# A change to a kernel

A Trainium2 kernel in raw Bass. Each change is traced through the code before it is run; then its result is given, and at the end why.

## The inputs

From the reference program:

~~~python
D_MODEL = 1024
BATCH = 1
SEQ = 128
DEPTH = 1
DEC_BATCH = 1
DEC_SEQ = 512
PAST_LEN = 128
GRID_W = 64
MLSTM_WIDTH = 1024
MLSTM_HEADS = 4
MLSTM_HEAD_DIM = MLSTM_WIDTH // MLSTM_HEADS
MLSTM_CHUNK = 64
S5_WIDTH = 512
S5_GROUP = 16
S5_GROUPS = S5_WIDTH // S5_GROUP
S5_STATE = 64
N_EXPERTS = 16
EXPERT_FF = 1536
CAPACITY_FACTOR = 2
N_DIRS = 2
N_MOD = 6
EPS = 1e-6
IN_SPLITS = [MLSTM_WIDTH, 2 * MLSTM_WIDTH, 3 * MLSTM_WIDTH, 4 * MLSTM_WIDTH,
             4 * MLSTM_WIDTH + 4 * MLSTM_HEADS,
             4 * MLSTM_WIDTH + 4 * MLSTM_HEADS + S5_WIDTH,
             4 * MLSTM_WIDTH + 4 * MLSTM_HEADS + S5_WIDTH + D_MODEL]
IN_COLS = 4 * MLSTM_WIDTH + 4 * MLSTM_HEADS + S5_WIDTH + 2 * D_MODEL
kernel_name = "hybrid_mlstm_s5_ec_diffusion_step"
~~~

The reference program's inputs, by name, type and shape:

~~~text
x_prompt: float32 [1, 128, 1024]
x_sample: float32 [1, 512, 1024]
state_mlstm_C: float32 [1, 1, 2, 4, 256, 256]
state_mlstm_n: float32 [1, 1, 2, 4, 256]
state_mlstm_m: float32 [1, 1, 2, 4]
state_s5_re: float32 [1, 1, 2, 32, 64]
state_s5_im: float32 [1, 1, 2, 32, 64]
c: float32 [1, 1024]
c_ctx: float32 [1024]
w_ada: float32 [1, 1024, 6144]
b_ada: float32 [1, 6144]
norm_mix: float32 [1, 1024]
norm_ffn: float32 [1, 1024]
w_in: float32 [1, 1024, 6672]
b_gate: float32 [1, 4, 4]
head_norm: float32 [1, 4, 256]
s5_a_re: float32 [1, 2, 32, 64]
s5_a_im: float32 [1, 2, 32, 64]
s5_log_dt: float32 [1, 2, 32]
s5_b_re: float32 [1, 32, 64, 16]
s5_b_im: float32 [1, 32, 64, 16]
s5_c_re: float32 [1, 2, 32, 16, 64]
s5_c_im: float32 [1, 2, 32, 16, 64]
s5_d: float32 [1, 512]
w_glu: float32 [1, 512, 512]
b_glu: float32 [1, 512]
w_pA: float32 [1, 1024, 1024]
w_pB: float32 [1, 512, 1024]
w_out: float32 [1, 1024, 1024]
w_router: float32 [1, 1024, 16]
b_router: float32 [1, 16]
w_e1: float32 [1, 16, 1024, 1536]
w_e3: float32 [1, 16, 1024, 1536]
w_e2: float32 [1, 16, 1536, 1024]
norm_final: float32 [1024]
~~~

## The kernel

This version passes the check below. Parts that the changes do not touch are left out, as marked.

~~~python
from contextlib import ExitStack
import numpy as np
import concourse.bass as bass
from concourse import mybir
F32 = mybir.dt.float32
F32R = mybir.dt.float32r
U32 = mybir.dt.uint32
I32 = mybir.dt.int32
ALU = mybir.AluOpType
ACT = mybir.ActivationFunctionType
AX = mybir.AxisListType
P = 128
# ... lines 13 to 18 left out
H, DH = 4, 256
# ... lines 20 to 49 left out
        self.eng, self.sem, self.n = eng, sem, 0
# ... lines 51 to 54 left out
def program(nc, ar, out):
    with ExitStack() as ctx:
# ... lines 57 to 59 left out
        def sem(name):
            if name not in sems:
                sems[name] = ctx.enter_context(nc.semaphore(name))
            return sems[name]
# ... lines 64 to 106 left out
        NU = 16
        NU_S5 = 13
        NCH = 4 * H + 2
        UNITS = 18
        def chunk_end(c):
            return UNITS * (c // 4) + ((4, 8, 13, 18)[c % 4] if c < 4 * H else (4, 6)[c - 4 * H])
# ... lines 113 to 146 left out
        landed, before, per_slot, last_in = [], [], [0] * (NSLOT + 1), [None] * (NSLOT + 1)
# ... lines 148 to 215 left out
        def act_gate(act, u, banks, stage):
            act.wait_ge(sem("gate_done"), u + 1)
            if u >= 2:
                act.wait_ge(sem(f"gate_out{u % 2}"), 16 * (u // 2))
            act.activation(stage[:, 0:LAT], PS[banks[0]][:, :], ACT.Sigmoid)
            act.activation(stage[:, LAT:TOK], PS[banks[1]][:, 0:CTX], ACT.Sigmoid).then_inc(sem("gate_sig"), 1)
        def store_gate(pool, u, stage):
            pool.wait_ge(sem("gate_sig"), u + 1)
            pool.dma_start(ar["gates"][u], stage).then_inc(sem(f"gate_out{u % 2}"), 16)
            if u % 2 and u // 2 + 2 < (NU_S5 + 1) // 2:
# ... lines 226 to 591 left out
        with ExitStack() as st:
# ... lines 593 to 627 left out
            def _(pool):
                for u in range(NU_S5):
                    store_gate(pool, u, gstage[u % 2])
            @block.tensor
            def _(pe):
                gates = iter(range(NU_S5))
# ... lines 634 to 686 left out
                def gate():
                    pe_gate(pe, next(gates), (4, 5))
# ... lines 689 to 728 left out
            def _(act):
                gates = iter(range(NU_S5))
                def gate():
                    u = next(gates)
# ... lines 733 to 835 left out
                        dve.wait_ge(sem("rows_turned"), 1)
                        c4 = PS[7][:, 0:NT * 24].rearrange("p (t x h) -> p t x h", t=NT, x=6)
                        dve.tensor_copy(colT[:, 0:4], c4[:, 0:4])
                        dve.tensor_copy(colT[:, 4, 0:2], c4[:, 4, 0:2])
                        dve.tensor_copy(colT[:, 4, 4:6], c4[:, 4, 4:6]).then_inc(sem("cols_taken"), 1)
                    dve.wait_ge(sem("lags_copied"), 4 * q + 4)
                    k0 = Kt[:, :, (L - 1) * GC:L * GC]
                    dve.tensor_tensor(k0, k0, kd[:], ALU.add).then_inc(sem("lags_ready"), 1)
                    if q + 1 < NQ:
                        coefficients_in(dve, v, q + 1)
                    dve.wait_ge(sem("v_copied"), 4 * q + 4)
                    dve.tensor_tensor(tz[:, 0], V[:, 0], Et[:, 0], ALU.mult)
                    dve.tensor_tensor(tz[:, 1], V[:, 1], Et[:, 1], ALU.mult)
                    dve.tensor_tensor(tz[:, 2], V[:, 1], Et[:, 0], ALU.mult)
                    v(dve.tensor_tensor(tz[:, 3], V[:, 0], Et[:, 1], ALU.mult))
                    dve.tensor_tensor(V[:, 0], tz[:, 0], tz[:, 1], ALU.add)
                    v(dve.tensor_tensor(V[:, 1], tz[:, 2], tz[:, 3], ALU.subtract))
                    for r in range(2):
                        v(dve.tensor_tensor_scan(Z[:, r].rearrange("p g n -> p (g n)"),
                                                 rt[:].rearrange("p g n -> p (g n)"),
                                                 V[:, r].rearrange("p g n -> p (g n)"), 0.0, ALU.mult, ALU.add))
                    dve.tensor_tensor(tz[:, 0], Z[:, 0], Et[:, 0], ALU.mult)
                    dve.tensor_tensor(tz[:, 1], Z[:, 1], Et[:, 1], ALU.mult)
                    dve.tensor_tensor(tz[:, 2], Z[:, 1], Et[:, 0], ALU.mult)
                    v(dve.tensor_tensor(tz[:, 3], Z[:, 0], Et[:, 1], ALU.mult))
                    dve.tensor_tensor(V[:, 0], tz[:, 0], tz[:, 1], ALU.subtract)
                    v(dve.tensor_tensor(V[:, 1], tz[:, 2], tz[:, 3], ALU.add))
                    dve.tensor_copy(xfin[:, :, g], V[:, :, :, NS_ - 1]).then_inc(sem("xfin_ready"), 1)
                    if q:
                        dve.wait_ge(sem("s5_y_done"), 2 * q)
                    else:
                        dve.wait_ge(sem("u_out1"), 32)
                    for r in range(2):
                        dve.tensor_copy(Xp[F, r, :, 0:JL], V[F, r, :, 0:JL])
                        dve.tensor_copy(Xp[F, r, :, JL:J], V[F, r, :, JL + 1:NS_ - 1])
                        dve.tensor_copy(Xp[B, r, :, 0:JL], V[B, r, :, 0:JL][:, :, ::-1])
                        ins = dve.tensor_copy(Xp[B, r, :, JL:J], V[B, r, :, JL + 1:NS_ - 1][:, :, ::-1])
                    ins.then_inc(sem("xp_copied"), 1)
                    dve_ada(dve, 4 + 2 * q, 7)
                    if q + 1 < NQ:
                        coefficients_out(dve, v, q + 1, 0)
                        coefficients_out(dve, v, q + 1, 1)
                dve_ada(dve, 11, 7)
        s5.close()
        haT = spare[:, 0:KD * TOK].rearrange("p (k t) -> p k t", k=KD)
        with ExitStack() as st:
            qk = sb("qk", [P, 2, 4, TOK], F32, st)
            vt = sb("vt", [P, 2, NT, DH + 1], F32, st)
            og = sb("og", [P, 2, NT, DH], F32, st)
            PW = LAT * 5 // 2 + CTX
            Pm = sb("Pm", [P, 2, PW], F32, st)
            negMd = sq
            Qs = rsb[:, 0:2 * (DH + 1)].rearrange("p (b n) -> p b n", b=2)
            nd = sb("nd", [P, 2, DH + 1], F32, st)
            rr = sb("rr", [P, 2], F32, st)
            hacc = sb("hacc", [P, NT, DH], F32, st)
            junk = sb("junk", [P, DH], F32, st)
            ssq = sb("ssq", [P, NT], F32, st)
            rs5 = sb("rs5", [P, NT], F32, st)
            C0 = sb("C0", [P, 4, DH + 1], F32, st)
            wk = sb("wk", [P, 2], F32, st)
            kw = spare[:, KD * TOK:KD * TOK + 2 * DH].rearrange("p (d n) -> p d n", d=2)
            Co = sb("Co", [P, 4, DH + 1], F32, st)
            selH = spare[0:H, KD * TOK + 2 * DH:KD * TOK + 2 * DH + H * P].rearrange("p (h n) -> p h n", h=H)
            zT = Pm[:].rearrange("p d n -> p (d n)")[:, 0:4 * TOK].rearrange("p (m t) -> p m t", m=4)
            wgl = qk[:, 1].rearrange("p m t -> p (m t)")[:, 0:4 * SW].rearrange("p (k n) -> p k n", k=4)
            sg = vt[:, 1].rearrange("p t n -> p (t n)")[:, 0:2 * TOK].rearrange("p (b t) -> p b t", b=2)
            block = st.enter_context(nc.Block())
            Cn = ar["Cn"].rearrange("d h (k p) n -> h d p k n", p=P)
            Cout = out["Cn"].rearrange("d h (k p) n -> h d p k n", p=P)
            OFF = {0: [0, 512, 896, 1152], 1: [0, 128, 384, 768]}
            @block.sync
            def _(sp):
                sp.dma_start(wgl.rearrange("p k n -> p (k n)"), ar["w_glu"]).then_inc(sem("wglu_in"), 16)
                load_weights(sp, CH_H + 2)
                for h in range(H):
                    if h:
                        load_weights(sp, CH_H + 2 * h + 3)
                        sp.wait_ge(sem("pv_done"), 10 * h)
                    for d in range(2):
# ... lines 916 to 931 stand in the diff
                    if u >= 3:
                        pe.wait_ge(sem("proj_copied"), u - 2)
                def turn_z(b):
                    if b >= 4:
                        pe.wait_ge(sem("z_in"), b - 3)
                    for i in range(4):
                        mm = pe.transpose(PS[4 + b % 4][:, i * J:(i + 1) * J],
                                          zC[:, 4 * (b % 2) + i, (b // 2) * P:(b // 2 + 1) * P], ident[0:J, 0:J])
                    mm.then_inc(sem("z_turned"), 1)
                def glu(m):
                    if m == 0:
                        pe.wait_ge(sem("wglu_in"), 16)
                        pe.wait_ge(sem("z_in"), 8)
                    if m >= 2:
                        pe.wait_ge(sem("glu_sig"), m - 1)
                    for k in range(4):
                        w = wgl[:, k, m * P:(m + 1) * P]
                        pe.matmul(PS[4 + m % 2][:, :], w, zT[:, k, 0:LAT], start=(k == 0), stop=(k == 3))
                        mm = pe.matmul(PS[6 + m % 2][:, 0:CTX], w, zT[:, k, LAT:TOK], start=(k == 0), stop=(k == 3))
                    mm.then_inc(sem("glu_done"), 1)
                def project_features(c, u):
                    pe.wait_ge(sem("w_low_ready"), c + 1)
                    high, low = chunk_high(c), chunk_low(c)
                    for m in range(high.shape[2] // P):
                        for x in range(2):
                            bank_free(u)
                            t = slice(x * TH, (x + 1) * TH)
                            n = slice(m * P, (m + 1) * P)
                            for k in range(KD):
                                pe.matmul(PS[u % 3][:, 0:TH], high[:, k, n], h_high[:, k, t], start=(k == 0), stop=False)
                                pe.matmul(PS[u % 3][:, 0:TH], high[:, k, n], h_low[:, k, t], start=False, stop=False)
                                mm = pe.matmul(PS[u % 3][:, 0:TH], low[:, k, n], h_high[:, k, t], start=False,
                                               stop=(k == 7))
                            mm.then_inc(sem("units_done"), 1)
                            u += 1
                def project_tokens(c, u):
                    pe.wait_ge(sem("w_low_ready"), c + 1)
                    high, low = chunk_high(c), chunk_low(c)
                    for t in range(NT):
                        bank_free(u)
                        tt = slice(t * P, (t + 1) * P)
                        for k in range(KD):
                            pe.matmul(PS[u % 3][:, 0:DH], h_high[:, k, tt], high[:, k, :], start=(k == 0), stop=False)
                            pe.matmul(PS[u % 3][:, 0:DH], h_high[:, k, tt], low[:, k, :], start=False, stop=False)
                            mm = pe.matmul(PS[u % 3][:, 0:DH], h_low[:, k, tt], high[:, k, :], start=False,
                                           stop=(k == 7))
                        mm.then_inc(sem("units_done"), 1)
                        u += 1
                def proj_qk(h):
                    project_features(4 * h, UNITS * h)
                    project_features(4 * h + 1, UNITS * h + 4)
                def proj_vo(h):
                    project_tokens(4 * h + 2, UNITS * h + 8)
                    project_tokens(4 * h + 3, UNITS * h + 13)
                def scores(h):
                    b = h % 2
                    if h:
                        pe.wait_ge(sem("co_ready"), 4 * h)
                        pe.wait_ge(sem("ha_ready"), 3 * h)
                    else:
                        pe.wait_ge(sem("sel_ready"), 1)
                        pe.wait_ge(sem("glu_sig"), 4)
                    for d in range(2):
                        pe.matmul(PS[3 + d][:, :], selH[:, h, :], negM[:, d, 0:LAT], start=True, stop=True)
                        mm = pe.matmul(PS[5][:, d * P:(d + 1) * P], selH[:, h, :], negM[:, d, LAT:TOK], start=True,
                                       stop=True)
                    mm.then_inc(sem("m_spread"), 1)
                    pe.wait_ge(sem("proj_copied"), UNITS * h + 8)
                    for s in range(NT):
                        if s == 4:
                            pe.wait_ge(sem("negmd_ready"), h + 1)
                        if 2 <= s < 4:
                            pe.wait_ge(sem("p_ready"), NT * h + s - 1)
                        for k in range(2):
                            if s < 4:
                                mm = pe.matmul(PS[6 + s % 2][:, :], qk[:, b, 2 + k, s * P:(s + 1) * P],
                                               qk[:, b, k, 0:LAT], start=(k == 0), stop=(k == 1))
                            else:
                                mm = pe.matmul(PS[5][:, 2 * P:3 * P], qk[:, b, 2 + k, LAT:TOK],
                                               qk[:, b, k, LAT:TOK], start=(k == 0), stop=(k == 1))
                        mm.then_inc(sem("scores_done"), 1)
                def values(h):
                    b = h % 2
                    pe.wait_ge(sem("p_ready"), NT * (h + 1))
                    pe.wait_ge(sem("proj_copied"), UNITS * h + 13)
# ... lines 1017 to 1019 left out
                    for n in range(10):
# ... lines 1021 to 1023 left out
                        if t < 4:
                            for k in range(2):
                                pe.matmul(PS[6 + d][:, 0:DH + 1], qk[:, b, k, t * P:(t + 1) * P],
# ... lines 1027 to 1038 left out
                def turn(h):
                    b = h % 2
                    pe.wait_ge(sem("proj_copied"), UNITS * (h + 1) + (16 if h + 1 < H else 4))
                    for k in range(2):
                        mm = pe.transpose(PS[0][:, k * P:(k + 1) * P], qk[:, b, 2 + k, LAT:TOK], ident)
# ... lines 1044 to 1053 left out
                    for n in range(4):
                        d, k = n // 2, n % 2
                        if n >= 2:
                            pe.wait_ge(sem("co_ready"), 4 * h + n - 1)
# ... lines 1058 to 1066 left out
                for h in range(H):
# ... lines 1068 to 1070 left out
                    else:
                        project_features(4 * H, UNITS * H)
# ... lines 1073 to 1075 left out
                    else:
                        project_features(4 * H + 1, UNITS * H + 4)
                    turn(h)
            @block.scalar
            def _(act):
# ... lines 1081 to 1095 left out
                def out_qk(h):
                    for j in range(8):
                        m, t = j // 2, slice(j % 2 * TH, (j % 2 + 1) * TH)
                        u = UNITS * h + j
                        act.wait_ge(sem("units_done"), u + 1)
                        act.activation(qk[:, h % 2, m, t], PS[u % 3][:, 0:TH], ACT.Copy,
                                       scale=DH ** -0.5 if m < 2 else 1.0).then_inc(sem("proj_copied"), 1)
                        if j % 4 == 0:
                            round_weights(4 * h + j // 4 + 1)
                def out_vo(h):
                    for j in range(2 * NT):
                        u = UNITS * h + 8 + j
                        act.wait_ge(sem("units_done"), u + 1)
                        if j < NT:
                            act.activation(vt[:, h % 2, j, 0:DH], PS[u % 3][:, 0:DH],
                                           ACT.Copy).then_inc(sem("proj_copied"), 1)
                        else:
                            act.activation(og[:, h % 2, j - NT, :], PS[u % 3][:, 0:DH],
                                           ACT.Sigmoid).then_inc(sem("proj_copied"), 1)
                        if j % NT == 0:
                            round_weights(4 * h + j // NT + 3)
                def out_gate(first, last):
                    for j in range(first, last):
                        u = UNITS * H + j
                        act.wait_ge(sem("units_done"), u + 1)
                        act.activation(qk[:, 0, j // 2, j % 2 * TH:(j % 2 + 1) * TH], PS[u % 3][:, 0:TH],
                                       ACT.Sigmoid).then_inc(sem("proj_copied"), 1)
# ... lines 1123 to 1154 left out
                def finish(h):
# ... lines 1156 to 1162 left out
                    if h:
                        act.wait_ge(sem("c_out"), 32 * h)
                    for n in range(4):
                        act.wait_ge(sem("c_done"), 4 * h + n + 1)
                        act.activation(Co[:, n, :], PS[6 + n % 2][:, 0:DH + 1], ACT.Copy).then_inc(sem("co_ready"), 1)
                act.wait_ge(sem("gate_out0"), 16 * 7)
                act.wait_ge(sem("gate_out1"), 16 * 6)
# ... lines 1170 to 1193 left out
            def _(dve):
# ... lines 1195 to 1219 left out
                def combine(h):
                    for n in range(10):
# ... lines 1222 to 1238 left out
                        dve.wait_ge(sem("proj_copied"), UNITS * h + 13 + t + 1)
# ... lines 1240 to 1245 left out
                    for t in range(NT):
                        ins = dve.tensor_scalar(hacc[:, t, :], hacc[:, t, :], rs5[:, t:t + 1], None, ALU.mult)
                    ins.then_inc(sem("hn_ready"), 1)
                    if h + 1 < H:
                        split_weights(4 * h + 7)
                        split_weights(4 * h + 8)
                    dve.wait_ge(sem("k_turned"), h + 1)
                    for d in range(2):
                        ins = dve.tensor_scalar(kw[:, d, :], PS[0][:, 0:2 * P], wk[:, d:d + 1], None, ALU.mult)
                    ins.then_inc(sem("kw_ready"), 1)
                for b in range(8):
                    dve.wait_ge(sem("z_turned"), b + 1)
                    dst = zT[:, b // 2, :].rearrange("p (j i) -> p i j", i=L)[:, 4 * (b % 2):4 * (b % 2) + 4, :]
                    dve.tensor_copy(dst, PS[4 + b % 4][:, 0:4 * J].rearrange("p (i j) -> p i j", i=4)
                                    ).then_inc(sem("z_in"), 1)
                for k in range(KD):
                    dve.wait_ge(sem("h_high_ready"), k + 1)
                    dve.tensor_tensor(h_low[:, k, :], hT[:, k, :], h_high[:, k, :].bitcast(F32),
                                      ALU.subtract).then_inc(sem("h_low_ready"), 1)
                split_weights(0)
                dve.wait_ge(sem("gelu"), 4)
                for m in range(4):
                    dve.wait_ge(sem("glu_sig"), m + 1)
                    dve.tensor_tensor(hbT[:, m, :], hbT[:, m, :], sg[:, m % 2, :], ALU.mult).then_inc(sem("hb_ready"), 1)
                dve.wait_ge(sem("hb_ready"), 4)
                dve.tensor_copy(selH[:], bc(ident[0:H, 0:H].unsqueeze(2), [H, H, P])).then_inc(sem("sel_ready"), 1)
                dve.memset(vt[:, :, :, DH:DH + 1], 1.0).then_inc(sem("ones_set"), 1)
                for c in range(1, 5):
                    split_weights(c)
                for h in range(H):
                    weigh(h)
                    for c in range(4 * h + 5, min(4 * h + 7, NCH)):
                        split_weights(c)
                    combine(h)
                    finish(h)
        moe_pieces = []
        for e in range(E + 1):
            for name in ("w1", "w3"):
                moe_pieces += [(name, e, c) for c in range(4) if e < E]
            moe_pieces += [("w2", e - 1, c) for c in range(4) if e]
        piece_at = {x: n for n, x in enumerate(moe_pieces)}
        flat = place[:].rearrange("p x n -> p (x n)")
        SLOTS = (12288, 15360, 8192, 0, 4096)
        ring_tail = []
        def ring(n):
            s = n % NR
            if s < len(SLOTS):
                return flat[:, SLOTS[s]:SLOTS[s] + PIECE]
            return ring_tail[0][:, s - len(SLOTS), :]
        def parts_before(s):
            return 16 * L if s < NQ else 0
        def pieces_of(s):
            return (len(moe_pieces) - s + NR - 1) // NR
        def load_piece(sp, n):
            name, e, c = moe_pieces[n]
            sp.dma_start(ring(n), ar["w_e" + name[1]][e, c]).then_inc(sem(f"part_in{n % NR}"), 16)
        with ExitStack() as st:
            mg = sb("mg", [P, KD, TOK], F32, st)
            sg = hT[:].rearrange("p (m j) t -> p m j t", m=2)
            tm = sb("tm", [P, 2, TH], F32, st)
            tmp = sb("tmp6", [P, TOK], F32, st)
            AHEAD, RING = 2, 3
            a_h = sb("a_h", [P, RING, TOK], F32R, st)
            a_l = sb("a_l", [P, RING, TOK], F32R, st)
            w_h = sb("w_h", [P, RING, 512], F32R, st)
            w_l = sb("w_l", [P, RING, 512], F32R, st)
            def operands(n):
                kind, m, k = steps[n]
                act_of = {"A": haT, "B": hbT, "O": mg}[kind]
                c = CH_O + m if kind == "O" else CH_M + m
                if kind in "AB":
                    return act_of[:, k, :], c, wslot_AB(c, kind)[:, k, :], 256, 0 if kind == "A" else 2
                return act_of[:, k, :], c, wslot(c)[:, k, :], 512, 0
            def after_step(n, kinds, leave):
                if n >= AHEAD:
                    kind, m, k = steps[n - AHEAD]
                    if kind in kinds and ends[kind + str(m)] == n - AHEAD + 1:
                        leave(kind, m)
            block = st.enter_context(nc.Block())
            @block.sync
# ... lines 1326 to 1332 stand in the diff
                for m in range(2):
                    load_sigmoids(m)
                sp.dma_start(xT[:], ar["xpos"]).then_inc(sem("xpos_in"), 16)
                for m in range(2, 4):
                    sp.wait_ge(sem("branch_used"), 8 * (m - 1))
                    load_sigmoids(m)
                    load_weights(sp, CH_M + m + 2)
                load_weights(sp, len(plan))
                sp.wait_ge(sem("parts_ready"), ends["B3"])
                for n in range(3):
                    load_piece(sp, n)
                sp.wait_ge(sem("parts_ready"), ends["O0"])
                load_piece(sp, 3)
                sp.wait_ge(sem("parts_ready"), ends["O1"])
                load_piece(sp, 4)
            @block.tensor
            def _(pe):
                for n, (kind, m, k) in enumerate(steps):
                    _, _, _, width, j0 = operands(n)
                    pe.wait_ge(sem("parts_ready"), n + 1)
                    for j in range(width // P):
                        for x in range(2):
                            bank = 2 * (j0 + j) + x
                            if k == 0:
                                if kind == "O" and m:
                                    pe.wait_ge(sem("x2_ready"), j + 1)
                                elif m or kind == "O":
                                    pe.wait_ge(sem("branch_used"), 8 * (3 if kind == "O" else m - 1) + bank + 1)
                            for i, (wp, ap) in enumerate(((w_h, a_h), (w_h, a_l), (w_l, a_h))):
                                mm = pe.matmul(PS[bank][:, 0:TH], wp[:, n % RING, j * P:(j + 1) * P],
                                               ap[:, n % RING, x * TH:(x + 1) * TH], start=(k == 0 and i == 0),
                                               stop=(i == 2 and n + 1 == ends[kind + str(m)]))
                    mm.then_inc(sem("step_done"), 1)
                pe.wait_ge(sem("x2_ready"), 5)
                pe_mean_square(pe, 1)
                pe.wait_ge(sem("wr_in"), 16)
                for k in range(KD):
                    pe.wait_ge(sem("modulated"), 8 + k + 1)
                    pe.matmul(PS[2][0:E, :], wr[:, k, :], hT[:, k, 0:LAT], start=(k == 0), stop=(k == 7))
                    mm = pe.matmul(PS[3][0:E, 0:CTX], wr[:, k, :], hT[:, k, LAT:TOK], start=(k == 0), stop=(k == 7))
                mm.then_inc(sem("logits_done"), 1)
            @block.scalar
            def _(act):
                for n, (kind, m, k) in enumerate(steps):
                    a_raw, c, w_raw, width, _ = operands(n)
                    have_weights(act, c)
                    if kind == "O":
                        act.wait_ge(sem("mg_ready"), k // 2 + 1)
                    if n >= RING:
                        act.wait_ge(sem("step_done"), n - RING + 1)
                    act.activation(a_h[:, n % RING, :], a_raw, ACT.Copy)
                    act.activation(w_h[:, n % RING, 0:width], w_raw, ACT.Copy).then_inc(sem("high_ready"), 1)
                for k in range(KD):
                    act.wait_ge(sem("x2_ready"), k + 1)
                    act_square(act, 1, k)
                act_rms(act, 1, tmp)
                act_modulate(act, 1, hT)
            @block.vector
            def _(dve):
                v = chain(dve, "dve")
                def leave(kind, m):
                    dve.wait_ge(sem("step_done"), ends[kind + str(m)])
                    if kind == "A":
                        dve.wait_ge(sem(f"sg_in{m % 2}"), 16 * (m // 2 + 1))
                        for b in range(4):
                            t = slice((b % 2) * TH, (b % 2 + 1) * TH)
                            dve.tensor_tensor(mg[:, 2 * m + b // 2, t], sg[:, m % 2, b // 2, t], PS[b][:, 0:TH],
                                              ALU.mult).then_inc(sem("branch_used"), 1)
                    elif kind == "B":
                        for b in range(4):
                            t = slice((b % 2) * TH, (b % 2 + 1) * TH)
                            dve.wait_ge(sem("order_dve"), v.n)
                            dve.tensor_tensor(tm[:, b % 2, :], sg[:, m % 2, 2 + b // 2, t], PS[4 + b][:, 0:TH],
                                              ALU.mult).then_inc(sem("branch_used"), 1)
                            dve.wait_ge(sem("branch_used"), 8 * m + 4 + b + 1)
                            x = mg[:, 2 * m + b // 2, t]
                            ins = dve.tensor_tensor(x, x, tm[:, b % 2, :], ALU.add)
                            if b == 3:
                                ins.then_inc(sem("mg_ready"), 1)
                                dve.wait_ge(sem("mg_ready"), m + 1)
# ... lines 1413 to 1657 left out
                                    mm = pe.matmul(PS[y_bank(e) + j // 2][TJ * g:TJ * g + TJ, 256 * (j % 2):256 * (j % 2) + 256],
                                                   hidT[:, e % 2, j, TJ * (3 * c + b):TJ * (3 * c + b) + TJ],
                                                   w[:, b, 256 * g:256 * g + 256],
                                                   start=(c == 0 and b == 0 and j != 1), stop=(c == 3 and b == 2),
                                                   skip_group_check=True)
                        mm.then_inc(sem("piece_used"), 1)
                for e in range(E):
                    pe.wait_ge(sem("x_turned"), e + 1)
                    if e:
                        pe.wait_ge(sem("silu_ready"), e)
                    up("w1", e, 0)
                    if e:
                        pe.wait_ge(sem("hid_ready"), e)
                    up("w3", e, 3)
                    if e:
                        down(e - 1)
                down(E - 1)
            @block.scalar
            def _(act):
                for e in range(E):
                    act.wait_ge(sem("piece_used"), piece_at["w1", e, 3] + 1)
                    if e:
                        act.wait_ge(sem("hid_ready"), e)
                    for j in range(NJ):
                        ins = act.activation(sl[:, j, :], PS[j][:, 0:FC], ACT.Silu)
                    ins.then_inc(sem("silu_ready"), 1)
            @block.vector
            def _(dve):
                def take_y(e):
                    dve.wait_ge(sem("piece_used"), piece_at["w2", e, 3] + 1)
                    if e >= 2:
                        dve.wait_ge(sem(f"y_out{e % 2}"), 16 * (e // 2))
                    for j in range(NJ):
                        n = min(TJ, CAP - TJ * j)
                        for g in range(NG):
                            ins = dve.scalar_tensor_tensor(
                                ys[TJ * j:TJ * j + n, e % 2, 256 * g:256 * g + 256],
                                PS[y_bank(e) + j // 2][TJ * g:TJ * g + n, 256 * (j % 2):256 * (j % 2) + 256],
                                gvr[TJ * g:TJ * g + n, j, e:e + 1], gate2[TJ * g:TJ * g + n, j // 2, :],
                                ALU.mult, ALU.mult)
                    ins.then_inc(sem("y_ready"), 1)
                def turn_x(e):
                    dve.wait_ge(sem(f"xe_in{e % 2}"), 16 * NJ * (e // 2 + 1))
                    if e >= 2:
                        dve.wait_ge(sem("piece_used"), piece_at["w3", e - 2, 3] + 1)
                    dve.transpose(x[:, e % 2].rearrange("p j k c -> p (j k c)"),
                                  xe[:, e % 2].rearrange("p j d -> p (j d)")).then_inc(sem("x_turned"), 1)
                turn_x(0)
                dve.wait_ge(sem("gate2_ready"), 1)
                for e in range(E):
                    if e + 1 < E:
                        turn_x(e + 1)
                    dve.wait_ge(sem("silu_ready"), e + 1)
                    dve.wait_ge(sem("piece_used"), piece_at["w3", e, 3] + 1)
                    if e:
                        dve.wait_ge(sem("hidT_ready"), e)
                    for j in range(NJ):
                        ins = dve.tensor_tensor(hid[:, j, :], sl[:, j, :], PS[3 + j][:, 0:FC], ALU.mult)
                    ins.then_inc(sem("hid_ready"), 1)
                    dve.wait_ge(sem("hid_ready"), e + 1)
                    if e >= 2:
                        dve.wait_ge(sem("piece_used"), piece_at["w2", e - 2, 3] + 1)
                    dve.transpose(hidT[:, e % 2].rearrange("p j f -> p (j f)"), hid.rearrange("p j f -> p (j f)")
                                  ).then_inc(sem("hidT_ready"), 1)
                    if e:
                        take_y(e - 1)
                take_y(E - 1)
        moe.close()
        with ExitStack() as st:
            mt = sb("mt", [P, NT, D], F32, st)
            y = sb("y", [P, NT, D], F32, st)
            junk = sb("junk9", [P, D], F32, st)
            ss = sb("ss", [P, NT], F32, st)
            rs = sb("rs", [P, NT], F32, st)
            block = st.enter_context(nc.Block())
            @block.sync
            def _(sp):
                for t in range(NT):
                    sp.dma_start(mt[:, t, :], ar["moe"][t * P:(t + 1) * P, :]).then_inc(sem(f"part_in{t}"), 16)
                for t in range(NT):
# ... lines 1738 to 1744 stand in the diff
                    act.wait_ge(sem("ms_inverse"), t + 1)
                    act.activation(rs[:, t:t + 1], ss[:, t:t + 1], ACT.Sqrt).then_inc(sem("rms_row"), 1)
                for t in range(NT):
                    act.wait_ge(sem(f"part_in{t}"), parts_before(t) + 16 * pieces_of(t) + 16)
                    if t:
                        act.wait_ge(sem("row_square"), t)
                    act.activation(junk[:], mt[:, t, :], ACT.Square, accum_out=ss[:, t:t + 1]
                                   ).then_inc(sem("row_square"), 1)
                    if t:
                        root(t - 1)
                root(NT - 1)
            @block.vector
            def _(dve):
                v = chain(dve, "dve")
                def finish(t):
                    dve.wait_ge(sem("rms_row"), t + 1)
                    dve.scalar_tensor_tensor(y[:, t, :], mt[:, t, :], rs[:, t:t + 1], nfin, ALU.mult,
                                             ALU.mult).then_inc(sem("y_done"), 1)
                dve.wait_ge(sem("nfin_in"), 16)
                for t in range(NT):
                    dve.wait_ge(sem("row_square"), t + 1)
                    v(dve.tensor_scalar(ss[:, t:t + 1], ss[:, t:t + 1], 1.0 / D, EPS, ALU.mult, ALU.add))
                    dve.reciprocal(ss[:, t:t + 1], ss[:, t:t + 1]).then_inc(sem("ms_inverse"), 1)
                    if t:
                        finish(t - 1)
                finish(NT - 1)
def _positions():
    q = D // 4
    n = np.arange(LAT)
    r, c = (n // 64).astype(np.float32), (n % 64).astype(np.float32)
    fr = (1.0 / (np.float32(10000.0) ** (np.arange(q, dtype=np.float32) / np.float32(q)))).astype(np.float32)
    er, ec = r[:, None] * fr, c[:, None] * fr
    return np.concatenate([np.sin(er), np.cos(er), np.sin(ec), np.cos(ec)], -1).astype(np.float32)
def _feature_major(a):
    return np.ascontiguousarray(np.asarray(a).reshape(a.shape[0], -1, P).transpose(2, 1, 0))
def _rows_of(w):
    return np.ascontiguousarray(w.reshape(-1, P, w.shape[1]).transpose(1, 0, 2)).reshape(P, -1)
def kernel(**inputs):
    import concourse.bacc as bacc
    from concourse.bass_utils import run_bass_kernel_spmd
    i = {k: np.asarray(v) for k, v in inputs.items()}
    col = lambda a, n: np.asarray(a).reshape(n, P).T
    both = lambda a: np.concatenate([a, a], 0)
    dirp = lambda a: np.asarray(a).reshape(2, GN, SP_).transpose(0, 2, 1).reshape(P, GN)
    c2 = np.stack([i["c"][0], i["c_ctx"]])
    arrays = {}
    arrays["par"] = np.concatenate([
        _feature_major(c2).reshape(P, 16), col(i["b_ada"][0], 48), col(i["norm_mix"][0], 8), col(i["norm_ffn"][0], 8),
        col(i["norm_final"], 8), col(i["head_norm"][0].reshape(-1), 8), col(i["b_glu"][0], 4),
        np.broadcast_to(i["b_router"][0][None], (P, E))], 1)
    arrays["consts"] = np.stack([np.eye(P), np.where(np.arange(P)[None] >= np.arange(P)[:, None], 0, -1e30),
                                 np.where(np.arange(P)[None] <= np.arange(P)[:, None], 0, -1e30)],
                                1).astype(np.float32)
    arrays["xT"] = _feature_major(np.concatenate([i["x_sample"][0], i["x_prompt"][0]], 0))
    at = _feature_major(_positions())
    arrays["pos"] = np.concatenate([at[:, 0:4, ::GRID_W].reshape(P, -1), at[:, 4:8, 0:GRID_W].reshape(P, -1)], 1)
    arrays["gbias"] = i["b_gate"][0].reshape(4 * H, 1)
    arrays["gpar"] = np.concatenate([i["b_gate"][0].T, i["state_mlstm_m"][0, 0].T], 1)
    ldt = np.repeat(i["s5_log_dt"][0], SP_, 0).reshape(P, GN)
    arrays["s5p"] = np.stack([dirp(i["s5_a_re"][0]), dirp(i["s5_a_im"][0]), ldt,
                              dirp(i["state_s5_re"][0, 0]), dirp(i["state_s5_im"][0, 0])], 1)
    arrays["s5bc"] = np.stack(
        [both(i[n][0].transpose(1, 0, 2)) for n in ("s5_b_re", "s5_b_im")]
        + [i[n][0].transpose(0, 3, 1, 2).reshape(P, GN, GC) for n in ("s5_c_re", "s5_c_im")], 1)
    arrays["s5d"] = i["s5_d"][0].reshape(GN, GC).T
    arrays["Cn"] = np.concatenate([i["state_mlstm_C"][0, 0], i["state_mlstm_n"][0, 0][..., None]], -1)
    w_in, w_out, w_pA, w_pB = i["w_in"][0], i["w_out"][0], i["w_pA"][0], i["w_pB"][0]
    arrays["w_ada"] = np.stack([_rows_of(i["w_ada"][0][:, 512 * c:512 * c + 512]) for c in [0, 2, 1, 3] + list(range(4, 12))])
    arrays["w_u"] = _rows_of(w_in[:, C_U:C_U + SW])
    arrays["w_g"] = _rows_of(np.pad(w_in[:, C_G:C_G + 16], ((0, 0), (0, 16))))
    side = lambda a, b, n, m: np.concatenate([w_in[:, a + n * m:a + n * m + n], w_in[:, b + n * m:b + n * m + n]], 1)
    arrays["w_qk"] = np.stack([_rows_of(side(C_Q, C_K, DH, h)) for h in range(H)])
    arrays["w_vo"] = np.stack([_rows_of(side(C_V, C_O, DH, h)) for h in range(H)])
    arrays["w_gate"] = np.stack([_rows_of(w_in[:, c + 256 * m:c + 256 * m + 256]) for m in range(4)
                                 for c in (C_GA, C_GB)])
    arrays["w_gtail"] = _rows_of(np.concatenate([w_in[:, C_GA + 896:C_GA + 1024], w_in[:, C_GB + 768:C_GB + 1024]], 1))
    arrays["w_pAB"] = np.stack([np.concatenate([_rows_of(w[:, c:c + 256]) for w in (w_pA, w_pB)], 1)
                                for c in range(0, D, 256)])
    arrays["w_out"] = np.stack([_rows_of(w_out[:, c:c + 512]) for c in range(0, D, 512)])
    arrays["w_glu"] = _rows_of(i["w_glu"][0])
# ... lines 1825 to 1831 left out
    ar = {k: nc.dram_tensor(k + "_dram", a.shape, mybir.dt.from_np(a.dtype), kind="ExternalInput").ap()
          for k, a in arrays.items()}
    ar["moe"] = nc.dram_tensor("moe_dram", (TOK, D), F32, kind="Internal").ap()
    ar["xpos"] = nc.dram_tensor("xpos_dram", (P, KD, TOK), F32, kind="Internal").ap()
    ar["gates"] = nc.dram_tensor("gates_dram", (16, P, TOK), F32, kind="Internal").ap()
    ar["u"] = nc.dram_tensor("u_dram", (SW, TOK), F32, kind="Internal").ap()
    ar["h2"] = nc.dram_tensor("h2_dram", (TOK, D), F32, kind="Internal").ap()
# ... lines 1839 to 1848 left out
~~~

## The check

Each version is built for the chip and then run in the instruction-level simulator with its race detector on. The run must end, and the outputs must be finite and agree with the reference within bounds. A version can fail by a data race, a semaphore race, a deadlock, NaN or inf, wrong values, a read of memory that it has not written, or a refusal by the build. The simulator fills memory that was never written with NaN and refuses most reads of bytes that still belong to an earlier tile.

## Change 1, to the kernel above

~~~diff
--- before.py
+++ after.py
@@ -916,16 +916,21 @@
                         sp.dma_start(C0[:, 2 * d:2 * d + 2, :], Cn[h, d]).then_inc(sem("c0_in"), 16)
                     load_weights(sp, CH_H + 2 * h + 4)
                 load_weights(sp, CH_M + NSLOT)
+                sp.wait_ge(sem("proj_copied"), UNITS * H + 2 * (NU - NU_S5))
+                sp.dma_start(ar["gates"][NU - 1], qk[:, 0, NU - 1 - NU_S5, :]
+                             ).then_inc(sem("gate_last"), 16)
+                sp.wait_ge(sem("co_ready"), 4 * H)
+                for d in range(2):
+                    sp.dma_start(Cout[H - 1, d], Co[:, 2 * d:2 * d + 2, :]).then_inc(sem("c_last"), 16)
             @block.gpsimd
             def _(pool):
-                for h in range(H):
+                for h in range(H - 1):
                     pool.wait_ge(sem("co_ready"), 4 * (h + 1))
                     for d in range(2):
                         pool.dma_start(Cout[h, d], Co[:, 2 * d:2 * d + 2, :]).then_inc(sem("c_out"), 16)
-                    if h == H - 2:
-                        for u in range(NU_S5, NU):
-                            pool.wait_ge(sem("proj_copied"), UNITS * H + 2 * (u - NU_S5) + 2)
-                            pool.dma_start(ar["gates"][u], qk[:, 0, u - NU_S5, :]).then_inc(sem(f"gate_out{u % 2}"), 16)
+                for u in range(NU_S5, NU - 1):
+                    pool.wait_ge(sem("proj_copied"), UNITS * H + 2 * (u - NU_S5) + 2)
+                    pool.dma_start(ar["gates"][u], qk[:, 0, u - NU_S5, :]).then_inc(sem(f"gate_out{u % 2}"), 16)
             @block.tensor
             def _(pe):
                 def bank_free(u):
@@ -1326,7 +1331,8 @@
             def _(sp):
                 sp.dma_start(wr[:].rearrange("p k e -> p (k e)"), ar["w_router"]).then_inc(sem("wr_in"), 16)
                 for x in range(2):
-                    sp.wait_ge(sem(f"gate_out{x}"), 16 * NU // 2)
+                    sp.wait_ge(sem(f"gate_out{x}"), 16 * (NU // 2 - x))
+                sp.wait_ge(sem("gate_last"), 16)
                 def load_sigmoids(m):
                     sp.dma_start(sg[:, m % 2], ar["gates"][4 * m:4 * m + 4].rearrange("j p t -> p j t")
                                  ).then_inc(sem(f"sg_in{m % 2}"), 16)
@@ -1738,7 +1744,8 @@
                     sp.wait_ge(sem("y_done"), t + 1)
                     sp.dma_start(out["y"][t * P:(t + 1) * P, :], y[:, t, :]).then_inc(sem("out_done"), 16)
                 sp.wait_ge(sem("out_done"), 16 * NT)
-                sp.wait_ge(sem("c_out"), 32 * H)
+                sp.wait_ge(sem("c_out"), 32 * (H - 1))
+                sp.wait_ge(sem("c_last"), 32)
             @block.scalar
             def _(act):
                 def root(t):
~~~

### Trace

1. The hunks, in order.
- Hunk 1a (mLSTM block, `sp`): adds a wait on `proj_copied`, a DMA of `qk[:, 0, 2, :]` into `ar["gates"][15]` on new semaphore `gate_last`, a wait on `co_ready`, and two DMAs of `Co` into `Cout[3, d]` on new semaphore `c_last`.
- Hunk 1b (`pool`): the `Cout` loop runs h = 0..2; the gate stores leave the `h == H - 2` branch, follow the loop, and cover u = 13, 14. Touches `co_ready`, `c_out`, `gate_out0`, `gate_out1`, `proj_copied`.
- Hunk 2 (merge block, `sp`): the `gate_out{x}` thresholds change; a wait `gate_last >= 16` is added.
- Hunk 3 (last block, `sp`): `c_out` threshold becomes 96; a wait `c_last >= 32` is added.

2. Is the new gate store's wait the right count? H = 4, UNITS = 18, NU = 16, NU_S5 = 13. New threshold: 72 + 2·3 = 78. The old pool wait for u = 15 was 72 + 2·2 + 2 = 78, the same. `out_gate` writes `qk[:, 0, j // 2, j % 2 * TH:(j % 2 + 1) * TH]` for unit u = 72 + j, one `proj_copied` increment each. Row 2 is j = 4, 5, units 76 and 77; the count is 78 after unit 77. `chunk_end(17)` = 72 + 6 = 78 agrees. All printed increments of `proj_copied` come from `act` activations, and the Trainium skill, "PSUM — Partial Sum Buffer", states that the ScalarE queue is strict FIFO, so 78 covers both halves. Source index `NU - 1 - NU_S5` = 2 equals the old `u - NU_S5`.

3. Can `qk[:, 0, 2, :]` be rewritten under the DMA? The writers of `qk[:, 0]` are `out_qk(h)` for h = 0, 2 and `out_gate`. All of them precede count 78, the last one. `turn(3)` reads `qk[:, 1, ...]`. No later writer of that row is printed in this block.

4. Is the new `Cout` store ordered after its data? `finish(h)` on `act` writes `Co[:, n, :]` for n = 0..3 with one `co_ready` increment each: 4, 8, 12, 16 after heads 0..3. The new wait is `4 * H` = 16, equal to the old `4 * (h + 1)` at h = 3. `Co[:, 0:2]` goes to `Cout[3, 0]` and `Co[:, 2:4]` to `Cout[3, 1]`, disjoint destinations, and no fifth head rewrites `Co`.

5. Does `act` still get its `c_out` counts? `act.wait_ge(sem("c_out"), 32 * h)` needs 32, 64, 96 at h = 1, 2, 3. The pool gives two increments of 16 per head: 32 after h = 0, 64 after h = 1, 96 after h = 2. Head h+1's stores wait on `co_ready >= 4 * (h + 2)`, which follows `act`'s wait for 32(h+1), so each threshold is met only by the full sum issued so far. Nothing needed the fourth pair except the final wait.

6. Did the pool's order change? Before: stores of h = 0, 1, 2, gates 13, 14, 15, stores of h = 3. After: stores of h = 0, 1, 2, gates 13, 14. The waits are 72 + 2 = 74 for u = 13 and 76 for u = 14, after j = 0, 1 and j = 2, 3. The waits removed with the dropped DMAs are `proj_copied >= 78` and `co_ready >= 16`; both reappear on `sp`. The sequence is a prefix of the old one.

7. Can the new waits on `sp` close a cycle? They stand at the end of its program in this block, after `load_weights(sp, CH_M + NSLOT)`. Every weight and `C0` load that `pe`, `act` and `dve` need in this block is issued before them. Count 78 and count 16 are produced by `act` without any further instruction from `sp`. In the next block `sp`'s first DMA now follows `co_ready >= 16`, which depends on nothing in that block. No cycle forms.

8. Do the `gate_out` totals match hunk 2? `store_gate` for u = 0..12 gives `gate_out0` seven stores (112) and `gate_out1` six (96); `act.wait_ge(sem("gate_out0"), 16 * 7)` and `16 * 6` confirm it. u = 13 brings `gate_out1` to 112, u = 14 brings `gate_out0` to 128. The old wait `16 * NU // 2` was 128 for both, with u = 15 as the eighth odd store. The new wait is 16·8 = 128 for x = 0 and 16·7 = 112 for x = 1. Both are full totals, so no partial sum meets them. `act`'s waits at 112 and 96 come before the rest of its program, hence before the counts 74 and 76 that release stores 13 and 14.

9. Is `ar["gates"][15]` landed before it is read? `load_sigmoids(3)` reads `ar["gates"][12:16]`. It is issued by `sp` after `sp.wait_ge(sem("gate_last"), 16)`. The Trainium skill, "DMA: Bandwidth & Descriptors", warns that the same queue does not order two DMAs and that only the full increment means the data has landed; here one DMA owns the semaphore and the wait is for its full 16.

10. Are the operands legal on `sp`? Both transfers are plain F32 SBUF to DRAM copies: `qk`, `Co` and `gates_dram` are F32. The declaration of `out["Cn"]` is left out; `C0` loads through the like-shaped `Cn` view already run on `sp`. The last dimension is contiguous: 640 elements for the gate, 257 for `Co`, over 128 partitions, so 256 runs per `Co` DMA, far below the 65,535 per engine limit of that page. The new semaphores `gate_last` and `c_last` are each incremented from one queue only, and `c_out` and `gate_out*` stay with the pool.

11. Is there room for two more semaphores? `sem()` allocates on first use. The core has 256; the full list of names is left out, so the total cannot be formed.

12. Can the next block overwrite `Co` or `qk` while the last stores still read them? The `with ExitStack() as st` closes and `mg`, `tm`, `tmp6`, `a_h`, `a_l`, `w_h`, `w_l` may take those bytes. In the printed lines the first writes, `act.activation(a_h[:, n % RING, :], ...)` and the `mg` writes in `leave`, wait on none of `c_last`, `gate_last`, `c_out`, `gate_out*`. By size, `Co` begins beyond qk 20,480 + vt 10,280 + og 10,240 + Pm 11,264 + about 12,400 bytes, near 64,700; the merge tensors total 20,480 + 2,560 + 2,560 + 2·7,680 + 2·6,144 = 53,248 bytes, so from a common base they end below `Co`. `qk[:, 0, 2]` at bytes 5,120..7,680 falls in `mg` rows 2; those are written by `leave` for m = 1, after `dve.wait_ge(sem(f"sg_in{m % 2}"), ...)`, whose DMA `sp` issues after `gate_last >= 16`. That read is ordered. For `Co`, any later reuse in the expert block would lie in omitted lines, and what the end of an `nc.Block()` does for DMAs in flight, the Trainium skill does not say.

13. Final waits: `c_out` totals 96 = 32·3; `c_last` totals 32 from two DMAs. Both are reachable and full.

14. Weighing. Every count matches its producers, and each moved DMA keeps its wait. The riskiest new access with a printed consumer is the gate 15 store, closed by `proj_copied >= 78` before it and `gate_last >= 16` after it. The remaining doubt is the `Co` read on the `sp` queue against later reuse of its bytes, a possible data race that the printed lines do not show, then the semaphore budget. The forecast is a pass.

Verdict before the run: it passes the check (chance of passing: 77 in 100).

### Result

The version passed the check.

## Why change 1 passed

A near version failed with a semaphore race:

~~~text
SemaphoreRace: SP (I-2413) increments semaphore 159:gate_out1 from 112 to 128 and is not ordered after Pool (I-5990)'s wait for it >= 112, which can be met by Pool (I-2429) (incremented it to 112) and also by this update: on hardware the wait may pass after either.
~~~

From that version to this one:

~~~diff
--- before.py
+++ after.py
@@ -919,8 +919,8 @@
                 sp.wait_ge(sem("proj_copied"), UNITS * H + 2 * (NU - NU_S5))
                 sp.dma_start(ar["gates"][NU - 1], qk[:, 0, NU - 1 - NU_S5, :]
-                             ).then_inc(sem(f"gate_out{(NU - 1) % 2}"), 16)
+                             ).then_inc(sem("gate_last"), 16)
                 sp.wait_ge(sem("co_ready"), 4 * H)
                 for d in range(2):
-                    sp.dma_start(Cout[H - 1, d], Co[:, 2 * d:2 * d + 2, :]).then_inc(sem("c_out"), 16)
+                    sp.dma_start(Cout[H - 1, d], Co[:, 2 * d:2 * d + 2, :]).then_inc(sem("c_last"), 16)
             @block.gpsimd
             def _(pool):
@@ -1332,5 +1332,6 @@
                 sp.dma_start(wr[:].rearrange("p k e -> p (k e)"), ar["w_router"]).then_inc(sem("wr_in"), 16)
                 for x in range(2):
-                    sp.wait_ge(sem(f"gate_out{x}"), 16 * NU // 2)
+                    sp.wait_ge(sem(f"gate_out{x}"), 16 * (NU // 2 - x))
+                sp.wait_ge(sem("gate_last"), 16)
                 def load_sigmoids(m):
                     sp.dma_start(sg[:, m % 2], ar["gates"][4 * m:4 * m + 4].rearrange("j p t -> p j t")
@@ -1744,5 +1745,6 @@
                     sp.dma_start(out["y"][t * P:(t + 1) * P, :], y[:, t, :]).then_inc(sem("out_done"), 16)
                 sp.wait_ge(sem("out_done"), 16 * NT)
-                sp.wait_ge(sem("c_out"), 32 * H)
+                sp.wait_ge(sem("c_out"), 32 * (H - 1))
+                sp.wait_ge(sem("c_last"), 32)
             @block.scalar
             def _(act):
~~~

The change could most easily have broken in the choice of semaphores for the stores moved from the pool to `sp`. In the near version the gate 15 store ended in ``.then_inc(sem(f"gate_out{(NU - 1) % 2}"), 16)``, so `gate_out1` had two queues behind it. The pool's store of u = 13 is the seventh odd one and brings the count to 7·16 = 112. `sp`'s store takes it from 112 to 128.

The message names a Pool wait for `gate_out1` >= 112. No such wait is printed, and the text shown does not tell where it comes from. The rule comes from the message: an increment that can also meet a wait must be ordered after it, or after the increments that the wait counted. The sum shows the danger: 96 plus `sp`'s 16 is also 112, while u = 13 may still be in flight. The Trainium skill, "DMA: Bandwidth & Descriptors", agrees: with two DMAs in flight on one semaphore, the later can fill the earlier one's count.

`sem("gate_last")` keeps it right. `gate_out1` stays with the pool and ends at 112, `16 * (NU // 2 - x)` asks for 128 and 112, and `sp.wait_ge(sem("gate_last"), 16)` covers gate 15. `c_last` separates `c_out` the same way; a version that lacks it alone is not shown.

The trace in hindsight. The forecast was right. Steps 8 to 10 decided it: full totals of 128 and 112, and each semaphore incremented from one queue. The trace noted the single-queue fact but never met the Pool wait at 112, which is not printed.



Step 3 leaned on the omitted call order, step 11 on the omitted semaphore list, and step 12 on a guessed common base and an assumed TH of 320. The result settles the semaphore budget, since the build accepted it. It also shows that the race detector found no conflict on `Co` or `qk`; the pass settles nothing about the chip.

To carry over. When a DMA moves from one issuing queue to another, check whether its completion semaphore is still incremented and waited on by the old queue; with a semaphore of its own, recount every threshold on the old one and look for the new wait before each reader and at the kernel's end.
